# A change to a kernel

A Trainium2 kernel in Tile for eight cores. Each change is traced through the code before it is run; then its result is given, and at the end why.

## The inputs

From the reference program:

~~~python
D_MODEL = 1024
BATCH = 1
SEQ = 1024
DEPTH = 2
MIX_WIDTH = D_MODEL
CONV_CH = MIX_WIDTH // 2
CONV_K = 31
ATT_HEADS = 4
ATT_HD = 64
ATT_VD = 2 * ATT_HD
ATT_OUT = ATT_HEADS * ATT_VD
QK_COLS = ATT_HEADS * 2 * ATT_HD
IN_COLS = 2 * CONV_CH + 2 * QK_COLS + ATT_OUT
ROT_DIM = ATT_HD // 4
ROPE_THETA = 500000.0
D_FF = 2816
FFN_K = 3
Q_BLOCK = 128
EPS = 1e-6
kernel_name = "hybrid_conformer_diffattn_convffn"
_drawn_inputs = setup_float32
def setup_float32(seed: int = 0) -> dict:
    key = jax.random.key(0)
    ks = jax.random.split(key, 24)
    f32 = jnp.float32
    def nrm(k, shape, scale):
        return jax.random.normal(k, shape, f32) * scale
    def gain(k, shape):
        return 1.0 + 0.02 * jax.random.normal(k, shape, f32)
    return {
        "x": jax.random.normal(ks[0], (BATCH, SEQ, D_MODEL), f32),
        "pre_mix_norm": gain(ks[1], (DEPTH, D_MODEL)),
        "w_in": nrm(ks[2], (DEPTH, D_MODEL, IN_COLS), D_MODEL ** -0.5),
        "conv_w": nrm(ks[3], (DEPTH, CONV_K, CONV_CH), CONV_K ** -0.5),
        "conv_b": nrm(ks[4], (DEPTH, CONV_CH), 0.02),
        "conv_ln_g": gain(ks[5], (DEPTH, CONV_CH)),
        "conv_ln_b": nrm(ks[6], (DEPTH, CONV_CH), 0.02),
        "lambda_q1": nrm(ks[7], (DEPTH, ATT_HD), 0.1),
        "lambda_k1": nrm(ks[8], (DEPTH, ATT_HD), 0.1),
        "lambda_q2": nrm(ks[9], (DEPTH, ATT_HD), 0.1),
        "lambda_k2": nrm(ks[10], (DEPTH, ATT_HD), 0.1),
        "subln_g": gain(ks[11], (DEPTH, ATT_VD)),
        "w_out": nrm(ks[12], (DEPTH, CONV_CH + ATT_OUT, D_MODEL), (CONV_CH + ATT_OUT) ** -0.5),
        "post_mix_norm": gain(ks[13], (DEPTH, D_MODEL)),
        "pre_ffn_norm": gain(ks[14], (DEPTH, D_MODEL)),
        "w_up": nrm(ks[15], (DEPTH, D_MODEL, 2 * D_FF), D_MODEL ** -0.5),
        "ffn_conv_w": nrm(ks[16], (DEPTH, FFN_K, 2 * D_FF), FFN_K ** -0.5),
        "ffn_conv_b": nrm(ks[17], (DEPTH, 2 * D_FF), 0.02),
        "w_down": nrm(ks[18], (DEPTH, D_FF, D_MODEL), D_FF ** -0.5),
        "post_ffn_norm": gain(ks[19], (DEPTH, D_MODEL)),
    }
def setup_float32(seed=0):
    import zlib
    import numpy as np
    out = dict(_drawn_inputs(seed))
    spreads = {}
    factors = {'conv_ln_g': 3.212,
     'conv_ln_b': 3.334,
     'lambda_q2': 3.456,
     'subln_g': 2.977,
     'post_ffn_norm': 3.672}
    for name, (base, spread) in spreads.items():
        noise = np.random.default_rng([zlib.crc32(name.encode()), seed]).standard_normal(out[name].shape)
        drawn = base * np.exp(spread * noise) if base else spread * noise
        out[name] = __import__('jax').numpy.asarray(drawn.astype(out[name].dtype))
    for name, factor in factors.items():
        out[name] = (out[name] * factor).astype(out[name].dtype)
    return out
def setup_inputs():
    return {k: jnp.asarray(v).astype(jnp.bfloat16) for k, v in setup_float32(0).items()}
~~~

## The kernel

This version passes the check below. Lines that stand in the diff are not repeated here, as marked.

~~~python
import math
import ml_dtypes
import numpy as np
import concourse.bass as bass
from concourse import mybir
BF = mybir.dt.bfloat16
F32 = mybir.dt.float32
ALU = mybir.AluOpType
AF = mybir.ActivationFunctionType
AX = mybir.AxisListType
ENG = mybir.EngineType
SEQ, D, DEPTH = 1024, 1024, 2
DFF, FSH = 2816, 352
EPS = 1e-6
GROUPS = [list(range(8))]
TS = [128, 128, 96]
def input_shard_spec():
    return {}
def _tables():
    ident = np.eye(128, dtype=np.float32)
    i = np.arange(128)
    mask = np.where(i[None, :] <= i[:, None], 0.0, -1e30).astype(np.float32)
    fold = (i[:, None] % 64 == i[None, :] % 64).astype(np.float32)
    perm = np.zeros((128, 128), np.float32)
    for m in range(128):
        if m % 64 < 8:
            perm[m + 8, m] = 1.0
        elif m % 64 < 16:
            perm[m - 8, m] = 1.0
    pos = np.arange(SEQ, dtype=np.float32)
    inv = (500000.0 ** (-np.arange(0, 16, 2, dtype=np.float32) / 16)).astype(np.float32)
    ang = pos[None, :] * inv[:, None]
    cos, sin = np.cos(ang), np.sin(ang)
    ct = np.ones((128, SEQ), np.float32)
    st = np.zeros((128, SEQ), np.float32)
    for base in (0, 64):
        ct[base:base + 8] = cos
        ct[base + 8:base + 16] = cos
        st[base:base + 8] = -sin
        st[base + 8:base + 16] = sin
    return np.concatenate([ident, mask, fold, perm, ct, st], axis=1).astype(ml_dtypes.bfloat16)
def kernel(tc, ins, outs):
    nc = tc.nc
    out = outs[0]
    pid = nc.sync.partition_id()
    V, A, G, T, SY = nc.vector, nc.scalar, nc.gpsimd, nc.tensor, nc.sync
    consts_d = nc.inline_tensor(_tables(), name="ktables")
    from contextlib import ExitStack
    with ExitStack() as ctx:
        cp = ctx.enter_context(tc.sbuf_pool(name="const", bufs=1))
        wp = ctx.enter_context(tc.sbuf_pool(name="wts", bufs=1))
        ap = ctx.enter_context(tc.sbuf_pool(name="act", bufs=1))
# ... lines 53 to 65 stand in the diff
        ctab = cp.tile([128, 512 + 2 * SEQ], BF, name="ctab")
        SY.dma_start(out=ctab[:, 0:512], in_=consts_d[:, 0:512])
        ident, mask, fold, perm = (ctab[:, k * 128:k * 128 + 128] for k in range(4))
        cosT = ctab[:, 512:512 + SEQ]
        sinT = ctab[:, 512 + SEQ:512 + 2 * SEQ]
        nv = cp.tile([128, 128], BF, name="nv")
        V.memset(nv[:], 0.0)
        for k, nme in enumerate(["pre_mix_norm", "post_mix_norm", "pre_ffn_norm", "post_ffn_norm"]):
            SY.dma_start(out=nv[k * 16:k * 16 + 16], in_=ins[nme].rearrange("l (k p) -> (l k) p", p=128))
        SY.dma_start(out=nv[64:72], in_=ins["conv_ln_g"].rearrange("l (k p) -> (l k) p", p=128))
        SY.dma_start(out=nv[72:80], in_=ins["conv_ln_b"].rearrange("l (k p) -> (l k) p", p=128))
        SY.dma_start(out=nv[80:82], in_=ins["subln_g"][:, :])
        SY.dma_start(out=nv[82:84, 0:64], in_=ins["conv_b"][:, bass.ds(pid * 64, 64)])
        wi, wo, wu, wd = {}, {}, {}, {}
# ... lines 80 to 110 stand in the diff
        cw = cp.tile([32, 128], BF, name="cw")
        V.memset(cw[:], 0.0)
        for l in range(DEPTH):
            SY.dma_start(out=cw[l * 16:l * 16 + 16, 0:64], in_=ins["conv_w"][l, 0:31:2, bass.ds(pid * 64, 64)])
            SY.dma_start(out=cw[l * 16 + 1:l * 16 + 16, 64:128], in_=ins["conv_w"][l, 1:31:2, bass.ds(pid * 64, 64)])
        fv = cp.tile([16, FSH], BF, name="fv")
        SY.dma_start(out=fv[0:12], in_=ins["ffn_conv_w"].rearrange("l k (h f) -> (l k h) f", h=2)[:, bass.ds(pid * FSH, FSH)])
        SY.dma_start(out=fv[12:16], in_=ins["ffn_conv_b"].rearrange("l (h f) -> (l h) f", h=2)[:, bass.ds(pid * FSH, FSH)])
        lamv = cp.tile([2, 4, 64], BF, name="lamv")
        for k, nme in enumerate(["lambda_q1", "lambda_k1", "lambda_q2", "lambda_k2"]):
            SY.dma_start(out=lamv[:, k], in_=ins[nme][:, :])
        load_wo(0)
# ... lines 123 to 129 stand in the diff
        V.memset(ones_d[:], 1.0 / 1024)
        ones_c = cp.tile([128, 128], BF, name="ones_c")
        V.memset(ones_c[:], 1.0 / 512)
        ones_v = cp.tile([128, 128], BF, name="ones_v")
        V.memset(ones_v[:], 1.0 / 128)
        ones_1 = cp.tile([128, 128], BF, name="ones_1")
        V.memset(ones_1[:], 1.0)
        def transposed(src, rows, name):
            ps = st_ps(BF)
            T.transpose(ps[0:128, 0:rows], src, ident[0:rows, 0:rows])
# ... lines 140 to 145 stand in the diff
            T.transpose(xps[:, k * 128:k * 128 + 128], xr[:, k * 128:k * 128 + 128], ident)
        for h in range(2):
            xt[h] = ap.tile([128, 8, 64], F32, name=f"xt{h}", tag=f"xt{h}", bufs=2)
            V.tensor_copy(xt[h][:], xps[:].rearrange("p (k f) -> p k f", k=8)[:, :, h * 64:h * 64 + 64])
        nvT = transposed(nv[0:84, :], 84, "nvT")
        def nvec(k, l):
            return nvT[:, k * 16 + l * 8:k * 16 + l * 8 + 8]
        def bc_r(v, n=64):
            return v.unsqueeze(2).to_broadcast([v.shape[0], v.shape[1], n])
# ... lines 155 to 168 stand in the diff
            return rstd_of(ps[:, 0:64], 64)
        def collective(dst, src, h, **pat):
            with tc.collective(replica_groups=GROUPS, shared_outs=[dst], sems=1, stream=f"s{h}") as cc:
                (recv,) = cc.sems
                inc = cc.remote_dma_broadcast_einops(dst, src, remote_sem=recv, **pat)
# ... lines 174 to 246 stand in the diff
            V.tensor_scalar(e[:], e[:], 1e15, None, ALU.min)
            lg = tp.tile([p, n], F32, name="sg_l", tag="lf" if n == 512 else "lfs", bufs=2 if n == 512 else 1)
# ... lines 249 to 255 stand in the diff
                for k in range(8):
                    T.matmul(ps[:], w[:, k, lo:lo + 128], x[:, :, k, :], start=k == 0, stop=k == 7)
                return ps
# ... lines 259 to 293 stand in the diff
            V.scalar_tensor_tensor(cs[:].rearrange("p a b -> p (a b)"), ps[0:64, :], nvT[0:64, 82 + l:83 + l],
                                   UP[0:64, c0:c0 + 512], ALU.add, ALU.add)
            cr = ap.tile([64, 8, 64], BF, name="cr", tag=f"cr{h}")
            collective(cr[:], cs[:], h, rearrange="R p S f -> S p R f")
            return cr
        def conv_ln(l, h, cr):
            ps = st_ps()
            for k in range(8):
                T.matmul(ps[:, 0:64], ones_c[0:64, :], cr[:, k], start=k == 0, stop=k == 7)
            mean = tp.tile([128, 64], F32, name="mean", tag="mean", bufs=2)
            V.tensor_copy(mean[:], ps[:, 0:64])
            d = tp.tile([128, 4, 64], BF, name="lnd", tag="lnd", bufs=1)
            for b in range(2):
# ... lines 307 to 312 stand in the diff
            r = rstd_of(ps[:, 0:64], 64, BF)
            V.tensor_tensor(d[:], d[:], bc_k(r[:], 4), ALU.mult)
# ... lines 315 to 331 stand in the diff
                for b in range(h + 1):
                    cols = min(512, nk - b * 512)
                    last = b == h
                    ps = sc_ps()
                    T.matmul(ps[:, 0:cols], qa[0:64, q * 128:q * 128 + 128], ka[0:64, b * 512:b * 512 + cols],
                             start=True, stop=not last)
                    if last:
# ... lines 339 to 352 stand in the diff
                ps = sc_ps()
                T.matmul(ps[:, off:512], ka[0:65, j * 128:j * 128 + 128], qa[0:65, c0 + off:c0 + 512],
                         start=True, stop=not dg)
                if dg:
# ... lines 357 to 431 stand in the diff
                half, q = c // 4, c % 4
                T.transpose(ps[half * 64:half * 64 + 64, q * 128:q * 128 + 128], xt[h][:, c, :], ident,
                            tile_position=(0, half * 64))
            ob = tp.tile([128, 512], BF, name="ob", tag="hb", bufs=2)
            V.tensor_copy(ob[:], ps[:, 0:512])
            oa = ap.tile([128, 8, 512], BF, name="oa", tag=f"hT{h}", bufs=1)
            collective(oa[:], ob[:], h, repeat="R p f -> S p R f")
# ... lines 439 to 462 stand in the diff
~~~

## The check

Each version is built for the chip and then run in the instruction-level simulator with its race detector on. The run must end, and the outputs must be finite and agree with the reference within bounds. A version can fail by a data race, a semaphore race, a deadlock, NaN or inf, wrong values, a read of memory that it has not written, or a refusal by the build. The simulator fills memory that was never written with NaN and refuses most reads of bytes that still belong to an earlier tile. Tile gives a tile its slot at its first write; tiles of one tag take their slots in the order in which the code first writes them, while other ready work may be reordered; a deadlock over slots is found when the kernel is built.

## Change 1, to the kernel above

~~~diff
--- before.py
+++ after.py
@@ -53,13 +53,20 @@
         tp = ctx.enter_context(tc.sbuf_pool(name="tmp", bufs=2))
         pp = ctx.enter_context(tc.psum_pool(name="ps", bufs=1))
         def mm_ps():
-            return pp.tile([128, 512], F32, name="mmps", tag="mm", bufs=3)
+            return pp.tile([128, 512], F32, name="mmps", tag="mm", bufs=2)
         def sc_ps():
             return pp.tile([128, 512], F32, name="scps", tag="sc", bufs=2)
         def os_ps():
             return pp.tile([128, 512], F32, name="osps", tag="os", bufs=2)
         def st_ps(dt=F32):
-            return pp.tile([128, 512 if dt == F32 else 1024], dt, name="stps", tag="st", bufs=1)
+            return pp.tile([128, 512 if dt == F32 else 1024], dt, name="stps", tag="st", bufs=2)
+        recent = []
+        def wdma(**kw):
+            i = SY.dma_start(**kw)
+            if len(recent) >= 3:
+                tc.add_manual_dep(i.ins, recent[-3].ins.name, mybir.DependencyInfo(
+                    mybir.DependencyClass.Sync, mybir.DependencyReason.DATA), reason="weights throttle")
+            recent.append(i)
         xr = cp.tile([128, D], BF, name="xr")
         for h in range(2):
             SY.dma_start(out=xr[h * 64:h * 64 + 64], in_=ins["x"][0, bass.ds(pid * 64 + h * 512, 64), :])
@@ -80,31 +87,32 @@
         def load_wi(l):
             t = wp.tile([128, 8, 384], BF, name="wi", tag="wi", bufs=2)
             src = ins["w_in"][l].rearrange("(k p) c -> p k c", p=128)
-            for k, base in enumerate([0, 512, 1024, 1536]):
-                SY.dma_start(out=t[:, :, k * 64:k * 64 + 64], in_=src[:, :, bass.ds(pid * 64 + base, 64)])
-            SY.dma_start(out=t[:, :, 256:384], in_=src[:, :, bass.ds((pid // 2) * 128 + 2048, 128)])
+            for k, base in ((2, 1024), (3, 1536)):
+                wdma(out=t[:, :, k * 64:k * 64 + 64], in_=src[:, :, bass.ds(pid * 64 + base, 64)])
+            wdma(out=t[:, :, 256:384], in_=src[:, :, bass.ds((pid // 2) * 128 + 2048, 128)])
+            for k, base in ((0, 0), (1, 512)):
+                wdma(out=t[:, :, k * 64:k * 64 + 64], in_=src[:, :, bass.ds(pid * 64 + base, 64)])
             wi[l] = t
         def load_wu(l):
             t = wp.tile([128, 8, 2 * FSH], BF, name="wu", tag="wu", bufs=1)
             src = ins["w_up"][l].rearrange("(k p) c -> p k c", p=128)
-            for h in range(2):
-                for k in range(0, 8, 4):
-                    SY.dma_start(out=t[:, k:k + 4, h * FSH:h * FSH + FSH],
-                                 in_=src[:, k:k + 4, bass.ds(pid * FSH + h * DFF, FSH)])
+            for k in range(0, 8, 2):
+                for h in range(2):
+                    wdma(out=t[:, k:k + 2, h * FSH:h * FSH + FSH],
+                         in_=src[:, k:k + 2, bass.ds(pid * FSH + h * DFF, FSH)])
             wu[l] = t
         def load_wo(l):
             t = wp.tile([128, 8, D], BF, name="wo", tag="wo", bufs=1)
             src = ins["w_out"][l].rearrange("(k p) c -> p k c", p=128)
-            for k in range(0, 8, 2):
-                SY.dma_start(out=t[:, k:k + 2], in_=src[:, k:k + 2])
+            for k in range(8):
+                wdma(out=t[:, k], in_=src[:, k])
             wo[l] = t
         def load_wd(l):
             t = wp.tile([128, 8, 3, D], BF, name="wd", tag="wd", bufs=1)
             src = ins["w_down"][l]
             for r in range(8):
-                blk = src[r * FSH:r * FSH + 256, :].rearrange("(t p) c -> p t c", p=128)
-                SY.dma_start(out=t[:, r, 0:2], in_=blk)
-                SY.dma_start(out=t[0:96, r, 2], in_=src[r * FSH + 256:(r + 1) * FSH, :])
+                for k in range(3):
+                    wdma(out=t[0:TS[k], r, k], in_=src[r * FSH + k * 128:r * FSH + k * 128 + TS[k], :])
             wd[l] = t
         load_wi(0)
         SY.dma_start(out=ctab[:, 512:], in_=consts_d[:, 512:])
@@ -123,7 +131,6 @@
         load_wu(0)
         load_wd(0)
         load_wi(1)
-        load_wu(1)
         epsT = cp.tile([128, 1], F32, name="epsT")
         V.memset(epsT[:], EPS)
         ones_d = cp.tile([128, 128], BF, name="ones_d")
@@ -140,6 +147,7 @@
             t = cp.tile([128, rows], F32, name=name)
             V.tensor_copy(t[:], ps[0:128, 0:rows])
             return t
+        A.preload_act_table_set("natural_log_exp_and_others")
         xt = {}
         xps = st_ps(BF)
         for k in range(8):
@@ -155,14 +163,16 @@
         def bc_k(v, k):
             return v.unsqueeze(1).to_broadcast([v.shape[0], k, v.shape[1]])
         def rstd_of(ps, n, dt=F32):
-            lnv = tp.tile([128, n], F32, name="lnv", tag=f"lnv{n}", bufs=2)
+            lnv = tp.tile([128, n], F32, name="lnv", tag=f"lnv{n}", bufs=2 if n == 64 else 1)
             A.activation(lnv[:], ps, AF.Ln, bias=epsT[:])
-            r = tp.tile([128, n], dt, name="rstd", tag=f"rstd{n}{dt}", bufs=2)
+            r = tp.tile([128, n], dt, name="rstd", tag=f"rstd{n}{dt}", bufs=2 if n == 64 else 1)
             A.activation(r[:], lnv[:], AF.Exp, scale=-0.5)
             return r
-        def row_stats(src):
+        def square8(src):
             sq = tp.tile([128, 8, 64], BF, name="sq", tag="sq", bufs=2)
             A.activation(sq[:], src, AF.Square)
+            return sq
+        def row_rstd(sq):
             ps = st_ps()
             for k in range(8):
                 T.matmul(ps[:, 0:64], ones_d[:], sq[:, k], start=k == 0, stop=k == 7)
@@ -174,73 +184,79 @@
                 cc.wait_inc(recv, inc, acquire=[dst])
         def norm_and_gather(h, gains):
             x = xt[h]
+            sq = square8(x[:])
             xg = tp.tile([128, 8, 64], F32, name="xg", tag="xm", bufs=2)
             V.tensor_tensor(xg[:], x[:], bc_r(gains), ALU.mult)
-            r = row_stats(x[:])
+            yield 0, 0.6
+            r = row_rstd(sq)
             hb = tp.tile([128, 8, 64], BF, name="hb", tag="hb", bufs=2)
             V.tensor_tensor(hb[:], xg[:], bc_k(r[:], 8), ALU.mult)
-            hT = ap.tile([128, 8, 8, 64], BF, name="hT", tag=f"hT{h}", bufs=1)
-            collective(hT[:].rearrange("p R k r -> p R (k r)"), hb[:].rearrange("p k r -> p (k r)"), h,
+            hT[h] = ap.tile([128, 8, 8, 64], BF, name="hT", tag=f"hT{h}", bufs=1)
+            collective(hT[h][:].rearrange("p R k r -> p R (k r)"), hb[:].rearrange("p k r -> p (k r)"), h,
                        repeat="R p f -> S p R f")
-            return hT
+            yield 0.3, 6.0
         def add_normed(h, ps, gains, dt=F32):
             m = ps[:].rearrange("p (k r) -> p k r", k=8)
+            sq = square8(m)
             mg = tp.tile([128, 8, 64], F32, name="mg", tag="xm", bufs=2)
-            r = row_stats(m)
             V.tensor_tensor(mg[:], m, bc_r(gains), ALU.mult)
+            yield 0, 0.7
+            r = row_rstd(sq)
             V.tensor_tensor(mg[:], mg[:], bc_k(r[:], 8), ALU.mult)
             x2 = ap.tile([128, 8, 64], dt, name="x2", tag=f"xt{h}" if dt == F32 else f"xo{h}", bufs=2 if dt == F32 else 1)
             V.tensor_tensor(x2[:], xt[h][:], mg[:], ALU.add)
             xt[h] = x2
+            yield 0.3, 2.2
         hT = {}
-        for h in range(2):
-            hT[h] = norm_and_gather(h, nvec(0, 0))
-        wT = transposed(cw[0:32, :], 32, "wT")
-        fT = [transposed(fv[:, t * 128:t * 128 + TS[t]], 16, f"fT{t}") if TS[t] == 128 else None for t in range(3)]
-        ps_ = st_ps(BF)
-        T.transpose(ps_[0:96, 0:16], fv[:, 256:352], ident[0:16, 0:16])
-        fT[2] = cp.tile([128, 16], F32, name="fT2")
-        V.tensor_copy(fT[2][0:96], ps_[0:96, 0:16])
-        diag = cp.tile([128, DEPTH, 8, 128], BF, name="diag")
-        for l in range(DEPTH):
-            for j in range(8):
-                G.tensor_scalar(diag[:, l, j, 0:64], fold[:, 0:64], wT[:, l * 16 + 15 - j:l * 16 + 16 - j], None, ALU.mult)
-                G.tensor_scalar(diag[:, l, j, 64:128], fold[:, 64:128], wT[:, l * 16 + 7 - j:l * 16 + 8 - j], None, ALU.mult)
-        lprod = cp.tile([2, 2, 64], F32, name="lprod")
-        V.tensor_tensor(lprod[:], lamv[:, 0:4:2], lamv[:, 1:4:2], ALU.mult)
-        lsum = cp.tile([2, 2], F32, name="lsum")
-        V.tensor_reduce(lsum[:], lprod[:], AX.X, ALU.add)
-        lexp = cp.tile([2, 2], F32, name="lexp")
-        A.activation(lexp[:], lsum[:], AF.Exp)
-        ldif = cp.tile([2, 1], F32, name="ldif")
-        V.tensor_tensor(ldif[:], lexp[:, 1:2], lexp[:, 0:1], ALU.subtract)
-        ldiag = cp.tile([2, 2], F32, name="ldiag")
-        V.tensor_scalar(ldiag[:], ident[0:2, 0:2], ldif[:], None, ALU.mult)
-        ones2 = cp.tile([2, 128], F32, name="ones2")
-        V.memset(ones2[:], 1.0)
-        lps = st_ps()
-        T.matmul(lps[:, 0:2], ones2[:], ldiag[:], start=True, stop=True)
-        nlam = cp.tile([128, 2], F32, name="nlam")
-        gsub = cp.tile([128, 2], F32, name="gsub")
-        for l in range(DEPTH):
-            li = 0.8 - 0.6 * math.exp(-0.3 * l)
-            V.tensor_scalar(nlam[:, l:l + 1], lps[:, l:l + 1], -li, None, ALU.add)
-            V.tensor_scalar(gsub[:, l:l + 1], nvT[:, 80 + l:81 + l], 1.0 - li, None, ALU.mult)
-        st = {}
-        def begin_layer(l):
-            U2 = ap.tile([128, 32 + SEQ], BF, name="U2", tag="U2")
-            V.memset(U2[:, 0:34], 0.0)
-            UP = ap.tile([64, 16 + SEQ], BF, name="UP", tag="UP")
-            V.memset(UP[:, 0:16], 0.0)
-            ka = ap.tile([65, SEQ], BF, name="ka", tag="ka")
-            V.memset(ka[64:65, :], 1.0)
-            qa = ap.tile([65, SEQ], BF, name="qa", tag="qa")
-            vv = ap.tile([128, 8, 128], BF, name="vv", tag="vv")
-            ub = [[ap.tile([128, 2 + SEQ], BF, name="ub", tag=f"ub{g}{t}") for t in range(3)] for g in range(2)]
-            for g in range(2):
-                for t in range(3):
-                    G.memset(ub[g][t][:, 0:2], 0.0)
-            st.update(U2=U2, UP=UP, ka=ka, qa=qa, vv=vv, ub=ub)
+        tabs = {}
+        def small_tables():
+            tabs["wT"] = wT = transposed(cw[0:32, :], 32, "wT")
+            fT = [transposed(fv[:, t * 128:t * 128 + 128], 16, f"fT{t}") for t in range(2)]
+            ps_ = st_ps(BF)
+            T.transpose(ps_[0:96, 0:16], fv[:, 256:352], ident[0:16, 0:16])
+            fT.append(cp.tile([128, 16], F32, name="fT2"))
+            V.tensor_copy(fT[2][0:96], ps_[0:96, 0:16])
+            tabs["fT"] = fT
+            tabs["diag"] = diag = cp.tile([128, DEPTH, 8, 128], BF, name="diag")
+            for l in range(DEPTH):
+                for j in range(8):
+                    G.tensor_scalar(diag[:, l, j, 0:64], fold[:, 0:64], wT[:, l * 16 + 15 - j:l * 16 + 16 - j], None, ALU.mult)
+                    G.tensor_scalar(diag[:, l, j, 64:128], fold[:, 64:128], wT[:, l * 16 + 7 - j:l * 16 + 8 - j], None, ALU.mult)
+            lprod = cp.tile([2, 2, 64], F32, name="lprod")
+            V.tensor_tensor(lprod[:], lamv[:, 0:4:2], lamv[:, 1:4:2], ALU.mult)
+            lsum = cp.tile([2, 2], F32, name="lsum")
+            V.tensor_reduce(lsum[:], lprod[:], AX.X, ALU.add)
+            lexp = cp.tile([2, 2], F32, name="lexp")
+            A.activation(lexp[:], lsum[:], AF.Exp)
+            ldif = cp.tile([2, 1], F32, name="ldif")
+            V.tensor_tensor(ldif[:], lexp[:, 1:2], lexp[:, 0:1], ALU.subtract)
+            ldiag = cp.tile([2, 2], F32, name="ldiag")
+            V.tensor_scalar(ldiag[:], ident[0:2, 0:2], ldif[:], None, ALU.mult)
+            ones2 = cp.tile([2, 128], F32, name="ones2")
+            V.memset(ones2[:], 1.0)
+            lps = st_ps()
+            T.matmul(lps[:, 0:2], ones2[:], ldiag[:], start=True, stop=True)
+            tabs["nlam"] = nlam = cp.tile([128, 2], F32, name="nlam")
+            tabs["gsub"] = gsub = cp.tile([128, 2], F32, name="gsub")
+            for l in range(DEPTH):
+                li = 0.8 - 0.6 * math.exp(-0.3 * l)
+                V.tensor_scalar(nlam[:, l:l + 1], lps[:, l:l + 1], -li, None, ALU.add)
+                V.tensor_scalar(gsub[:, l:l + 1], nvT[:, 80 + l:81 + l], 1.0 - li, None, ALU.mult)
+        states = {}
+        def state(l):
+            if l in states:
+                return states[l]
+            U2 = ap.tile([128, 32 + SEQ], BF, name="U2", tag="U2", bufs=2)
+            G.memset(U2[:, 0:34], 0.0)
+            UP = ap.tile([64, 16 + SEQ], BF, name="UP", tag="UP", bufs=2)
+            G.memset(UP[:, 0:16], 0.0)
+            ka = ap.tile([65, SEQ], BF, name="ka", tag="ka", bufs=2)
+            G.memset(ka[64:65, :], 1.0)
+            qa = ap.tile([65, SEQ], BF, name="qa", tag="qa", bufs=2)
+            vv = ap.tile([128, 8, 128], BF, name="vv", tag="vv", bufs=2)
+            halo = ap.tile([128, 6, 2], BF, name="halo", tag="halo", bufs=2)
+            states[l] = dict(U2=U2, UP=UP, ka=ka, qa=qa, vv=vv, halo=halo)
+            return states[l]
         def sigmoid(dst, src, p, n, tag):
             e = tp.tile([p, n], BF, name="sg_e", tag=f"sge{tag}", bufs=1)
             A.activation(e[:], src, AF.Exp, scale=-1.0)
@@ -249,7 +265,7 @@
             A.activation(lg[:], e[:], AF.Ln, bias=1.0)
             A.activation(dst, lg[:], AF.Exp, scale=-1.0)
         def in_proj(l, h):
-            w, x = wi[l], hT[h]
+            w, x, st = wi[l], hT[h], state(l)
             c0 = h * 512
             def proj(lo):
                 ps = mm_ps()
@@ -259,35 +275,40 @@
             ps = proj(128)
             raw = tp.tile([128, 512], BF, name="raw", tag="raw", bufs=2)
             A.activation(raw[:], ps[:], AF.Copy)
-            rp = mm_ps()
-            T.matmul(rp[:], perm, raw[:], start=True, stop=True)
             t1 = tp.tile([128, 512], BF, name="t1", tag="t1", bufs=1)
             V.tensor_tensor(t1[:], raw[:], cosT[:, c0:c0 + 512], ALU.mult)
-            t2 = tp.tile([128, 512], BF, name="t2", tag="t2", bufs=1)
-            V.tensor_tensor(t2[:], rp[:], sinT[:, c0:c0 + 512], ALU.mult)
-            V.tensor_tensor(st["qa"][0:64, c0:c0 + 512], t1[0:64], t2[0:64], ALU.add)
-            V.tensor_tensor(st["ka"][0:64, c0:c0 + 512], t1[64:128], t2[64:128], ALU.add)
+            yield 1.7, 0
             ps = proj(256)
             vt = tp.tile([128, 512], BF, name="vt", tag="raw", bufs=2)
             A.activation(vt[:], ps[:], AF.Copy)
+            rp = mm_ps()
+            T.matmul(rp[:], perm, raw[:], start=True, stop=True)
+            t2 = tp.tile([128, 512], BF, name="t2", tag="t2", bufs=1)
+            V.tensor_tensor(t2[:], rp[:], sinT[:, c0:c0 + 512], ALU.mult)
+            V.tensor_tensor(st["ka"][0:64, c0:c0 + 512], t1[64:128], t2[64:128], ALU.add)
+            V.tensor_tensor(st["qa"][0:64, c0:c0 + 512], t1[0:64], t2[0:64], ALU.add)
+            yield 1.9, 0
+            ps = proj(0)
+            sg = tp.tile([64, 512], BF, name="sg", tag="sg", bufs=1)
+            sigmoid(sg[:], ps[64:128, :], 64, 512, "a")
+            U2 = st["U2"]
+            V.tensor_tensor(U2[0:64, 32 + c0:32 + c0 + 512], ps[0:64, :], sg[:], ALU.mult)
+            n = 512 if h == 0 else 511
+            V.tensor_copy(U2[64:128, 33 + c0:33 + c0 + n], U2[0:64, 32 + c0:32 + c0 + n])
+            yield 1.7, 0
             vp = st_ps(BF)
             for t in range(4):
                 T.transpose(vp[:, t * 128:t * 128 + 128], vt[:, t * 128:t * 128 + 128], ident)
             V.tensor_copy(st["vv"][:, h * 4:h * 4 + 4, :], vp[:, 0:512].rearrange("p (t v) -> p t v", t=4))
-            ps = proj(0)
-            sg = tp.tile([64, 512], BF, name="sg", tag="sg", bufs=1)
-            sigmoid(sg[:], ps[64:128, :], 64, 512, "a")
-            U2, UP = st["U2"], st["UP"]
-            V.tensor_tensor(U2[0:64, 32 + c0:32 + c0 + 512], ps[0:64, :], sg[:], ALU.mult)
-            n = 512 if h == 0 else 511
-            V.tensor_copy(U2[64:128, 33 + c0:33 + c0 + n], U2[0:64, 32 + c0:32 + c0 + n])
+            yield 0.3, 0
         def conv(l, h):
+            st = state(l)
             U2, UP = st["U2"], st["UP"]
             c0 = h * 512
             ps = mm_ps()
             for j in range(8):
                 lo = 32 + c0 - 2 * j
-                T.matmul(ps[:], diag[:, l, j, :], U2[:, lo:lo + 512], start=j == 0, stop=j == 7)
+                T.matmul(ps[:], tabs["diag"][:, l, j, :], U2[:, lo:lo + 512], start=j == 0, stop=j == 7)
             n = 512 if h == 0 else 496
             A.activation(UP[0:64, 16 + c0:16 + c0 + n], ps[64:128, 0:n], AF.Copy)
             cs = tp.tile([64, 8, 64], BF, name="cs", tag="cs", bufs=1)
@@ -307,6 +328,7 @@
                 V.tensor_tensor(d[b * 64:b * 64 + 64], cr[:, b:8:2], bc_k(mean[0:64], 4), ALU.subtract)
             sq = tp.tile([128, 4, 64], BF, name="lnsq", tag="lnsq", bufs=1)
             A.activation(sq[:], d[:], AF.Square)
+            yield
             ps = st_ps()
             for k in range(4):
                 T.matmul(ps[:, 0:64], ones_c[:], sq[:, k], start=k == 0, stop=k == 3)
@@ -315,17 +337,21 @@
             y = tp.tile([128, 4, 64], BF, name="lny", tag="lny", bufs=1)
             V.tensor_tensor(y[:], d[:], bc_r(nvT[:, 64 + l * 4:68 + l * 4]), ALU.mult)
             V.tensor_tensor(y[:], y[:], bc_r(nvT[:, 72 + l * 4:76 + l * 4]), ALU.add)
+            yield
             sg = tp.tile([128, 256], BF, name="lnsg", tag="lnsg", bufs=1)
             yf = y[:].rearrange("p a b -> p (a b)")
             sigmoid(sg[:], yf, 128, 256, "b")
-            ck = ap.tile([128, 4, 64], BF, name="ck", tag=f"ck{h}")
-            V.tensor_tensor(ck[:].rearrange("p a b -> p (a b)"), yf, sg[:], ALU.mult)
-            return ck
+            ck[h] = ap.tile([128, 4, 64], BF, name="ck", tag=f"ck{h}")
+            V.tensor_tensor(ck[h][:].rearrange("p a b -> p (a b)"), yf, sg[:], ALU.mult)
+            yield
+        ck, orv, gr = {}, {}, {}
         def attention(l, h):
+            st = state(l)
             qa, ka, vv = st["qa"], st["ka"], st["vv"]
             c0 = h * 512
             mx = tp.tile([128, 4], BF, name="mx", tag="mx", bufs=2)
             mx2 = tp.tile([128, 2, 4], F32, name="mx2", tag="mx2", bufs=2) if h else None
+            cr = None
             for qi in range(4):
                 q = h * 4 + qi
                 nk = (q + 1) * 128
@@ -339,14 +365,25 @@
                         T.matmul(ps[:, cols - 128:cols], ident, mask, start=False, stop=True)
                     dst = mx2[:, b, qi:qi + 1] if h else mx[:, qi:qi + 1]
                     V.tensor_reduce(dst, ps[:, 0:cols], AX.X, ALU.max)
+                    yield 0.3, 0
+                if qi == 1:
+                    cr = conv(l, h)
+                    yield 1.7, 0
             if h:
                 V.tensor_tensor(mx[:], mx2[:, 0], mx2[:, 1], ALU.max)
+            yield 0, 0.8
             ps = sc_ps()
             for qi in range(4):
                 T.matmul(ps[0:1, qi * 128:qi * 128 + 128], mx[:, qi:qi + 1], ident, start=True, stop=True)
             A.activation(qa[64:65, c0:c0 + 512], ps[0:1, :], AF.Copy, scale=-1.0)
+            yield 0.3, 0.8
             n = 4 * (h + 1)
             ops, sps = os_ps(), os_ps()
+            ln = conv_ln(l, h, cr)
+            pend = None
+            def av(j, off, p):
+                T.matmul(ops[:, off:512], vv[:, j, :], p[:, off:512], start=j == 0, stop=j == n - 1)
+                T.matmul(sps[:, off:512], ones_1[:], p[:, off:512], start=j == 0, stop=j == n - 1)
             for j in range(n):
                 off = max(0, j * 128 - c0)
                 dg = j * 128 >= c0
@@ -357,75 +394,98 @@
                     T.matmul(ps[:, off:off + 128], mask, ident, start=False, stop=True)
                 p = tp.tile([128, 512], BF, name="pT", tag="pT", bufs=3)
                 A.activation(p[:, off:512], ps[:, off:512], AF.Exp, scale=0.125)
-                T.matmul(ops[:, off:512], vv[:, j, :], p[:, off:512], start=j == 0, stop=j == n - 1)
-                T.matmul(sps[:, off:512], ones_1[:], p[:, off:512], start=j == 0, stop=j == n - 1)
+                if pend:
+                    av(*pend)
+                pend = (j, off, p)
+                yield 0.65, 0
+                if j % 2 == 1:
+                    next(ln, None)
+            av(*pend)
             ls = tp.tile([128, 512], F32, name="ls", tag="lf", bufs=2)
             A.activation(ls[:], sps[:], AF.Ln)
             rs = tp.tile([128, 512], BF, name="rs", tag="rs", bufs=1)
             A.activation(rs[:], ls[:], AF.Exp, scale=-1.0)
-            os_ = tp.tile([128, 8, 64], BF, name="os_", tag="os_", bufs=2)
+            os_ = tp.tile([128, 8, 64], BF, name="os_", tag="os_", bufs=1)
             V.tensor_tensor(os_[:].rearrange("p a b -> p (a b)"), ops[:], rs[:], ALU.mult)
-            orv = ap.tile([128, 8, 64], BF, name="orv", tag=f"orv{h}")
-            collective(orv[:], os_[:], h, rearrange="R p S f -> S p R f")
-            return orv
-        def mix_out(l, h, ck, orv):
+            orv[h] = ap.tile([128, 8, 64], BF, name="orv", tag=f"orv{h}")
+            collective(orv[h][:], os_[:], h, rearrange="R p S f -> S p R f")
+            yield 0.4, 1.0
+            for _ in ln:
+                yield 0, 0.5
+            yield 0, 2.0
+        def mix_out(l, h):
             o = tp.tile([128, 4, 64], BF, name="oc", tag="oc", bufs=1)
-            V.scalar_tensor_tensor(o[:], orv[:, 1:8:2], nlam[:, l:l + 1], orv[:, 0:8:2], ALU.mult, ALU.add)
+            V.scalar_tensor_tensor(o[:], orv[h][:, 1:8:2], tabs["nlam"][:, l:l + 1], orv[h][:, 0:8:2], ALU.mult, ALU.add)
             sq = tp.tile([128, 256], BF, name="osq", tag="osq", bufs=1)
             of = o[:].rearrange("p a b -> p (a b)")
             A.activation(sq[:], of, AF.Square)
+            yield 0, 0.8
             ps = st_ps()
             T.matmul(ps[:, 0:256], ones_v[:], sq[:], start=True, stop=True)
             r = rstd_of(ps[:, 0:256], 256, BF)
             ok = tp.tile([128, 4, 64], BF, name="ok", tag="ok", bufs=1)
-            V.scalar_tensor_tensor(ok[:].rearrange("p a b -> p (a b)"), of, gsub[:, l:l + 1], r[:], ALU.mult, ALU.mult)
-            mp = mm_ps()
+            V.scalar_tensor_tensor(ok[:].rearrange("p a b -> p (a b)"), of, tabs["gsub"][:, l:l + 1], r[:], ALU.mult, ALU.mult)
+            yield 0.1, 1.3
+            mp = os_ps()
             for c in range(8):
                 for k in range(8):
-                    rhs = ck[:, k] if k < 4 else ok[:, k - 4]
+                    rhs = ck[h][:, k] if k < 4 else ok[:, k - 4]
                     T.matmul(mp[:, c * 64:c * 64 + 64], wo[l][:, k, c * 128:c * 128 + 128], rhs, start=k == 0, stop=k == 7)
-            add_normed(h, mp, nvec(1, l))
-            return norm_and_gather(h, nvec(2, l))
-        def ffn_up(l, h, x):
-            c0 = h * 512
-            w = wu[l]
+            yield 2.1, 0
+            yield from add_normed(h, mp, nvec(1, l))
+            yield from norm_and_gather(h, nvec(2, l))
+        def ffn_up(l, h):
+            x, w, fT = hT[h], wu[l], tabs["fT"]
+            halo = state(l)["halo"]
             gs = tp.tile([128, 8, 3, 64], BF, name="gs", tag="gs", bufs=2)
             G.memset(gs[96:128, :, 2, :], 0.0)
+            ys = []
             for t in range(3):
                 P = TS[t]
-                ys = []
                 for g in range(2):
                     ps = mm_ps()
                     lo = g * FSH + t * 128
                     for k in range(8):
                         T.matmul(ps[0:P, :], w[:, k, lo:lo + P], x[:, :, k, :], start=k == 0, stop=k == 7)
-                    u = st["ub"][g][t]
-                    A.activation(u[0:P, 2 + c0:2 + c0 + 512], ps[0:P, :], AF.Copy)
-                    y = tp.tile([128, 512], BF, name="y", tag=f"y{g}", bufs=2)
+                    u = tp.tile([128, 514], BF, name="u", tag="u", bufs=3)
+                    if h == 0:
+                        G.memset(u[0:P, 0:2], 0.0)
+                    else:
+                        G.tensor_copy(u[0:P, 0:2], halo[0:P, g * 3 + t])
+                    A.activation(u[0:P, 2:514], ps[0:P, :], AF.Copy)
+                    if h == 0:
+                        G.tensor_copy(halo[0:P, g * 3 + t], u[0:P, 512:514])
+                    y = tp.tile([128, 512], BF, name="y", tag="y", bufs=6)
                     tap = [fT[t][0:P, l * 6 + k * 2 + g:l * 6 + k * 2 + g + 1] for k in range(3)]
                     bias = fT[t][0:P, 12 + l * 2 + g:13 + l * 2 + g]
-                    V.tensor_scalar(y[0:P], u[0:P, 2 + c0:514 + c0], tap[2], bias, ALU.mult, ALU.add)
-                    V.scalar_tensor_tensor(y[0:P], u[0:P, 1 + c0:513 + c0], tap[1], y[0:P], ALU.mult, ALU.add)
-                    V.scalar_tensor_tensor(y[0:P], u[0:P, c0:512 + c0], tap[0], y[0:P], ALU.mult, ALU.add)
+                    V.tensor_scalar(y[0:P], u[0:P, 2:514], tap[2], bias, ALU.mult, ALU.add)
+                    V.scalar_tensor_tensor(y[0:P], u[0:P, 1:513], tap[1], y[0:P], ALU.mult, ALU.add)
+                    V.scalar_tensor_tensor(y[0:P], u[0:P, 0:512], tap[0], y[0:P], ALU.mult, ALU.add)
                     ys.append(y)
-                ge = tp.tile([128, 512], BF, name="ge", tag="ge", bufs=1)
-                A.activation(ge[0:P], ys[0][0:P], AF.Gelu_apprx_tanh)
+                    yield 1.7, 0
+            yield 0, 1.0
+            for t in range(3):
+                P = TS[t]
+                ge = ys[2 * t]
+                A.activation(ge[0:P], ys[2 * t][0:P], AF.Gelu_apprx_tanh)
                 V.tensor_tensor(gs[0:P, :, t, :], ge[0:P].rearrange("p (s r) -> p s r", s=8),
-                                ys[1][0:P].rearrange("p (s r) -> p s r", s=8), ALU.mult)
-            gr = ap.tile([128, 8, 3, 64], BF, name="gr", tag=f"gr{h}")
-            collective(gr[:].rearrange("p S t r -> p S (t r)"), gs[:].rearrange("p S t r -> p S (t r)"), h,
+                                ys[2 * t + 1][0:P].rearrange("p (s r) -> p s r", s=8), ALU.mult)
+            A.preload_act_table_set("natural_log_exp_and_others")
+            gr[h] = ap.tile([128, 8, 3, 64], BF, name="gr", tag=f"gr{h}")
+            collective(gr[h][:].rearrange("p S t r -> p S (t r)"), gs[:].rearrange("p S t r -> p S (t r)"), h,
                        rearrange="R p S f -> S p R f")
-            return gr
-        def ffn_down(l, h, gr):
-            mp = mm_ps()
+            yield 0, 5.0
+        def ffn_down(l, h):
+            mp = os_ps()
             for c in range(8):
                 for r in range(8):
                     for t in range(3):
                         T.matmul(mp[:, c * 64:c * 64 + 64], wd[l][0:TS[t], r, t, c * 128:c * 128 + 128],
-                                 gr[0:TS[t], r, t, :], start=r == 0 and t == 0, stop=r == 7 and t == 2)
-            add_normed(h, mp, nvec(3, l), F32 if l + 1 < DEPTH else BF)
+                                 gr[h][0:TS[t], r, t, :], start=r == 0 and t == 0, stop=r == 7 and t == 2)
+                yield 0.8, 0
+            yield from add_normed(h, mp, nvec(3, l), F32 if l + 1 < DEPTH else BF)
             if l + 1 < DEPTH:
-                return norm_and_gather(h, nvec(0, l + 1))
+                yield from norm_and_gather(h, nvec(0, l + 1))
         def emit_out(h):
             ps = st_ps(BF)
             for c in range(8):
@@ -439,24 +499,43 @@
             dst = out[0, h * 512:h * 512 + 512, :].rearrange("(R r) (c f) -> c r R f", r=64, c=2)
             for c in range(2):
                 SY.dma_start(out=dst[c], in_=oa[c * 64:c * 64 + 64])
-        for l in range(DEPTH):
-            begin_layer(l)
-            if l == 1:
-                load_wo(1)
-            cr, orv, ck = {}, {}, {}
-            for h in range(2):
-                in_proj(l, h)
-                cr[h] = conv(l, h)
-                orv[h] = attention(l, h)
-                ck[h] = conv_ln(l, h, cr[h])
-            for h in range(2):
-                hT[h] = mix_out(l, h, ck[h], orv[h])
-            gr = {}
-            for h in range(2):
-                gr[h] = ffn_up(l, h, hT[h])
-            if l == 1:
-                load_wd(1)
-            for h in range(2):
-                hT[h] = ffn_down(l, h, gr[h])
-        for h in range(2):
-            emit_out(h)
+            yield 0.5, 0
+        done = set()
+        def mark(*key):
+            done.add(key)
+            stage, l, _ = key
+            if (stage, l, 0) in done and (stage, l, 1) in done and l + 1 < DEPTH:
+                {"mix": load_wo, "up": load_wu, "down": load_wd}.get(stage, lambda _l: None)(l + 1)
+        def stream(h):
+            yield from norm_and_gather(h, nvec(0, 0))
+            if h == 0:
+                small_tables()
+            for l in range(DEPTH):
+                for stage, fn in (("in", in_proj), ("att", attention), ("mix", mix_out), ("up", ffn_up), ("down", ffn_down)):
+                    if h == 1 and stage in ("in", "up"):
+                        while (stage, l, 0) not in done:
+                            yield None
+                    yield from fn(l, h)
+                    mark(stage, l, h)
+            yield from emit_out(h)
+        with tc.manual_schedule(engines={ENG.PE, ENG.Activation, ENG.DVE}):
+            th = [stream(0), stream(1)]
+            ready = [0.0, 0.0]
+            alive = [True, True]
+            pe = 0.0
+            while any(alive):
+                cand = [h for h in range(2) if alive[h]]
+                h = min(cand, key=lambda i: (max(ready[i], pe), i))
+                try:
+                    v = next(th[h])
+                except StopIteration:
+                    alive[h] = False
+                    continue
+                if v is None:
+                    ready[h] = max(ready[1 - h], pe) + 0.01
+                    continue
+                cost, lat = v
+                start = max(pe, ready[h])
+                if cost:
+                    pe = start + cost
+                ready[h] = start + cost + lat
~~~

### Trace

1. The hunks in order.
 - PSUM tags: `mm` goes from 3 to 2 bufs and `st` from 1 to 2. With `sc` 2 and `os` 2 the total is 8 banks.
 - `wdma` adds a manual dependency on the third-last weight load.
 - Loaders: smaller pieces in a new order; `load_wu(1)` leaves the prologue.
 - `preload_act_table_set` is added. `lnv256` and `rstd256` drop to 1 buf.
 - `row_stats` splits into `square8` and `row_rstd`, with yields. The setup code becomes `small_tables`, and `begin_layer` becomes `state(l)` with 2 bufs per tag and a `halo` in place of `ub`.
 - `in_proj`, `conv_ln`, `attention`, `mix_out`, `ffn_up` and `ffn_down` become generators. `mp` moves from `mm` to `os`; tag `u` has 3 bufs, `y` 6, `os_` 1.
 - The main loop becomes two streams, interleaved by a cost model inside `tc.manual_schedule(engines={ENG.PE, ENG.Activation, ENG.DVE})`.

2. Weight loads. `load_wd` writes `t[0:TS[k], r, k]` from rows `r*352 + k*128`, for 128, 128 and 96 rows, which is the range the old form covered. `load_wi` fills columns 128-256, 256-384, then 0-128, so all 384 are written. `load_wu` covers k = 0..7 in pairs. `load_wu(1)` is issued by `mark("up", 0, 1)`, before any layer 1 read. These close.

3. Names and space. `tabs["diag"]`, `fT`, `nlam` and `gsub` are filled when stream 0 first resumes after its gather, before any `conv`. `halo` is written by h = 0 in `G.tensor_copy(halo[0:P, ...], u[0:P, 512:514])`, and `while (stage, l, 0) not in done` holds back h = 1's read. Space: the six `ub` tiles (about 12.3 KB) go, along with `ge` and some halved tags. The doubled state tags, `u` and two more `y` buffers add about 15 KB. Net growth is near zero.

4. Tiles held across yields are the question, because the order on PE, Activation and DVE is the emission order. If stream A waits for a slot held by stream B, and B's releasing work is emitted later on the blocked engine, nothing moves. Every `mm`, `sc` and `st` tile is written and read inside one step, so those tags cannot be caught. Tags `sq` and `xm` hold one tile per stream with 2 bufs. `pT` needs two pending tiles plus one new, and has 3. The remaining candidates are `t1`, `lnd`, `lny`, `oc`, `ok` (1 buf each) and `os` (2 banks, with attention taking both).

5. The scheduler by hand, layer 0. The key is `(max(ready[i], pe), i)`, so a tie goes to stream 0.
 - Both gathers: ready0 = 6.9, ready1 = 7.2.
 - Stream 0 runs `in_proj` from 6.9 to 12.5, then scores and `conv` to 15.4, and pauses 0.8. Stream 1 fits in its first projection (17.1). Stream 0 does the `mx` step (17.4), and stream 1 its second (19.3).
 - Stream 0 runs j = 0..3 unbroken to 21.9 and then reads `ops` and `sps`. Both banks are free before stream 1 needs any.
 - Stream 0's second `ln` step is emitted at 21.9 and its third at 24.0. Stream 1's first comes after 33.0, so `lnd`, `lnsq` and `lny` close.

6. Continuing, with `os` in view.
 - Stream 0's `mix_out` writes `mp` at 29.6-31.7. The tie at 31.7 goes to stream 0, which emits `square8(m)` and the `mg` product. Stream 1 starts j = 0 only afterwards, and its first `av` comes at 32.35. The bank is released by then.
 - Stream 1's attention ends at 37.9. Stream 0 runs its six `ffn_up` steps from 42.85 to 53.05.
 - Stream 1's `mp` is written at 53.05-55.15 and read at 55.15. Stream 0's `ffn_down` runs from 60.15 to 66.55 without a break, since it wins every tie.
 - `oc` and `ok` are never live in both streams.
 Layer 0 closes as far as this point.

7. The turn into layer 1.
 - Stream 1 takes `ffn_up` between 66.55 and 77.35. Its `gr` exchange is emitted at 78.35 with latency 5.0, so ready1 = 83.35.
 - Stream 0's next gather is emitted at 73.65, so ready0 = 79.95. It runs `in_proj(1, 0)` to 85.55 and scores with `conv` to 88.45, then yields `0, 0.8`, so ready0 = 89.25.
 - At 88.45 stream 1 is the minimum. It enters `ffn_down(0, 1)`: `mp = os_ps()`, the matmuls for c = 0, `yield 0.8, 0`. One `os` bank is now held, and pe = 89.25.
 - Tie at 89.25: stream 0 emits the `mx` transposes (pe 89.55, ready0 90.35). Stream 1 emits c = 1 (90.35).
 - Tie at 90.35: stream 0 emits j = 0 (91.0), then j = 1, whose `av(0, ...)` makes the first writes to `ops` and `sps`.

8. Can that `av` get both banks? `mp` owns one until `add_normed` reads it in `square8(m)` and `V.tensor_tensor(mg[:], m, ...)`. Those come only after c = 2..7, which stream 1 has not emitted. `ops` takes the second bank, and `T.matmul(sps[:, off:512], ones_1[:], ...)` finds none. The matmuls c = 2..7 stand behind it on PE, and by the Trainium skill's TensorE page matmuls start and complete in program order; only weight loads are pulled ahead. `mp` is therefore never finished, never read and never released.

9. Does rounding or the cost model rescue it? The ties compare sums formed the same way, such as 88.45 + 0.8 on both sides. If one went to stream 1, only an extra c step or two would be emitted before stream 0's key was lower. Eight c steps need 6.4 units, and stream 0 waits 1.6 at most. Once stream 0 reaches j = 0 it wins every tie through j = 3, so stream 1 cannot finish `mp` first. The order is fixed in Python, identical on all cores and every run.

10. Remaining places, briefly. `UP` and `U2` columns of h = 0 are written at 13.1 and earlier, before stream 1's `conv` near 25.5. `xt{h}` has 2 bufs for old and new. The manual dependency that `wdma` adds is only on an earlier load. How `manual_schedule` treats an order it cannot place is not printed. Its name and engine set state that PE keeps the emission order, and the verdict rests on that.

11. Weighing. No fault of values, of unwritten reads or of operand rules was found. The one fault is certain by the traced order: in layer 1, stream 0's attention asks for two `os` banks while stream 1's half-emitted `ffn_down` of layer 0 holds one of the two. The expected result is a slot deadlock, found when the kernel is built.

Verdict before the run: it deadlocks (chance of passing: 6 in 100).

### Result

The version deadlocked.

~~~text
concourse.bass_interp.DeadlockException: Deadlock detected!
Tile u_2118 (needed by I-2119, InstMemset from kernel.py::452) is waiting for a slot of tag 'u' (without tag= or offset=, a tile's tag is its name) of pool 'tmp' (bufs=3); all of that tag's slots are held by u_2067, u_2084, u_2101.
Tile wd_2001 (needed by I-2002, InstDMACopy from kernel.py::65) is waiting for a slot of tag 'wd' (without tag= or offset=, a tile's tag is its name) of pool 'wts' (bufs=1); all of that tag's slots are held by wd_165.
Tile osps_1614 (needed by I-1626, InstMatmult from kernel.py::386) is waiting for a slot of tag 'os' of pool 'ps' (bufs=2); all of that tag's slots are held by osps_1558, osps_1613.
If the tiles on a line above must be live at the same time, raise bufs= for their tag or give some of them another tag.
Core 0, ins I-1628, InstMatmult from kernel.py::323 deadlocked waiting for instruction I-1626, InstMatmult from kernel.py::386 to start in instruction I-1628
Core 0, ins I-1629, InstMatmult from kernel.py::323 deadlocked waiting for instruction I-1628, InstMatmult from kernel.py::323 to start in instruction I-1629
Core 0, ins I-1630, InstMatmult from kernel.py::323 deadlocked waiting for instruction I-1629, InstMatmult from kernel.py::323 to start in instruction I-1630
Core 0, ins I-1637, InstTensorCopy from kernel.py::325 deadlocked waiting for instruction I-1635, InstMatmult from kernel.py::323 to complete in instruction I-1637
Core 0, ins I-1639, InstTensorTensor from kernel.py::328 deadlocked waiting for instruction I-1637, InstTensorCopy from /o
~~~

## Trying a fix

Steps 7 and 8 found it: osps_1558 is `mp` of `ffn_down(0, 1)`, osps_1613 is `ops`, and osps_1614 is the `sps` that I-1626 needs. Held across yields, both `mp` tiles belong in tag `mm`, where a requesting stream holds none; the u and wd lines only follow.

~~~diff
--- before.py
+++ after.py
@@ -427,5 +427,5 @@
             V.scalar_tensor_tensor(ok[:].rearrange("p a b -> p (a b)"), of, tabs["gsub"][:, l:l + 1], r[:], ALU.mult, ALU.mult)
             yield 0.1, 1.3
-            mp = os_ps()
+            mp = mm_ps()
             for c in range(8):
                 for k in range(8):
@@ -477,5 +477,5 @@
             yield 0, 5.0
         def ffn_down(l, h):
-            mp = os_ps()
+            mp = mm_ps()
             for c in range(8):
                 for r in range(8):
~~~

Only attention uses `os` now, and the two streams' attention loops never overlap in the computed order. One `mp` leaves one `mm` bank, enough because every other `mm` tile is read within its step; two `mp` tiles fill both but need no third. PSUM stays at 8 banks. Layer 1, followed by hand, shows no clash on `t1`, `lnd`, `oc`, `ok` or `y`. The remaining risk is a race hidden by the deadlock. Chance of passing: 84 in 100.

The patched version passed the check.

The pass confirms that moving both `mp` tiles to `mm` cures the slot deadlock for the check, with no yield changed; the patched version was not run on a chip. It gives up the change's placement of `mp` in `os`. The separate need of `mix_out` for its half of the patch was not tested alone. Attention still holds both `os` banks across yields without an `"att"` gate, so other cost constants could expose it.

## Why change 1 failed

The rule comes from the code and the message: a tile left half emitted across a `yield` must leave enough slots of its tag free for the tiles that the other stream allocates ahead of it on that engine. `tc.manual_schedule` keeps the emission order, so a release emitted later on PE cannot help. Before the change, `mp = mm_ps()` and whole stages called one after another protected these lines.

On a chip. The build stops while the instructions are being ordered, so no program exists and nothing reaches a chip.

The trace in hindsight. The forecast of the deadlock was right, by the real cause; steps 7 and 8 decided it. Counting tiles and instructions from the code confirms the traced order: c = 0, `mx`, c = 1, j = 0, j = 1.

Step 4 is false in "The remaining candidates are `t1`, `lnd`, `lny`, `oc`, `ok` (1 buf each) and `os`": `raw` and `vt` (tag `raw`), `mx`, `mx2`, `gs`, the `y` tiles, and `lnsq` and `osq` (1 buf each) also stay live across yields; step 5 takes up only `lnsq` of these. They do not cause this result, and the patched version passes with them unchanged.

Step 10 rested on unprinted behaviour of `manual_schedule`; the message settles that its order is kept and refused.

To carry over. When a change interleaves generators under a fixed engine order, list every tile live across a `yield`. For each tag, check that the other stream's next allocation either finds a free slot or comes after the instructions that release one.
